# A change to a kernel

A Trainium2 kernel in Tile. Each change is traced through the code before it is run; then its result is given, and at the end why.

## The inputs

From the reference program:

~~~python
D_MODEL = 1024
BATCH = 1
SEQ = 2048
DEPTH = 1
CHUNK = 64
D_POOL = D_MODEL // 2
POOL_WINDOWS = (2, 4, 8, 16)
N_POOL_GROUPS = len(POOL_WINDOWS)
POOL_GROUP_DIM = D_POOL // N_POOL_GROUPS
D_ATTN = D_MODEL - D_POOL
N_HEADS = 8
HEAD_DIM = D_ATTN // N_HEADS
LEFT_CHUNKS = 8
BAND = LEFT_CHUNKS + 1
REL_MAX = 128
REL_MIN = CHUNK - 1
N_REL = REL_MIN + REL_MAX + 1
D_FF = 4 * D_MODEL
D_IN = D_POOL + 3 * D_ATTN
N_MOD = 6
ALPHA = (2.0 * DEPTH) ** 0.25
BETA = (8.0 * DEPTH) ** -0.25
LN_EPS = 1e-5
MASK_VALUE = -1e30
kernel_name = "hybrid_pool_chunkattn_deepnorm_adaln"
_drawn_inputs = setup_inputs
def setup_inputs(seed: int = 0) -> dict:
    key = jax.random.key(seed)
    ks = jax.random.split(key, 16)
    f32 = jnp.float32
    nrm = lambda k, shape, s: jax.random.normal(k, shape, f32) * s
    return {
        "x": nrm(ks[0], (BATCH, SEQ, D_MODEL), 1.0),
        "c": nrm(ks[1], (BATCH, D_MODEL), 1.0),
        "w_ada": nrm(ks[2], (DEPTH, D_MODEL, N_MOD * D_MODEL), 0.1 * D_MODEL ** -0.5),
        "b_ada": nrm(ks[3], (DEPTH, N_MOD * D_MODEL), 0.02),
        "w_in": nrm(ks[4], (DEPTH, D_MODEL, D_IN), D_MODEL ** -0.5),
        "w_pool": nrm(ks[5], (DEPTH, N_POOL_GROUPS, POOL_GROUP_DIM, POOL_GROUP_DIM), POOL_GROUP_DIM ** -0.5),
        "pool_scale": 1.0 + nrm(ks[6], (DEPTH, D_POOL), 0.1),
        "rel_bias": nrm(ks[7], (DEPTH, N_HEADS, N_REL), 0.1),
        "w_out": nrm(ks[8], (DEPTH, D_MODEL, D_MODEL), BETA * D_MODEL ** -0.5),
        "ln1_g": 1.0 + nrm(ks[9], (DEPTH, D_MODEL), 0.02),
        "ln1_b": nrm(ks[10], (DEPTH, D_MODEL), 0.02),
        "w_ff1": nrm(ks[11], (DEPTH, D_MODEL, D_FF), D_MODEL ** -0.5),
        "w_ff2": nrm(ks[12], (DEPTH, D_FF, D_MODEL), BETA * D_FF ** -0.5),
        "ln2_g": 1.0 + nrm(ks[13], (DEPTH, D_MODEL), 0.02),
        "ln2_b": nrm(ks[14], (DEPTH, D_MODEL), 0.02),
    }
def setup_inputs(seed=0):
    import zlib
    import numpy as np
    out = dict(_drawn_inputs(seed))
    spreads = {}
    factors = {'rel_bias': 8.0, 'ln1_g': 2.735, 'ln1_b': 2.763, 'ln2_g': 2.75, 'ln2_b': 2.873}
    for name, (base, spread) in spreads.items():
        noise = np.random.default_rng([zlib.crc32(name.encode()), seed]).standard_normal(out[name].shape)
        drawn = base * np.exp(spread * noise) if base else spread * noise
        out[name] = __import__('jax').numpy.asarray(drawn.astype(out[name].dtype))
    for name, factor in factors.items():
        out[name] = (out[name] * factor).astype(out[name].dtype)
    return out
~~~

## The kernel

This version passes the check below. Parts that the changes do not touch are left out, as marked.

~~~python
from contextlib import ExitStack
import concourse.bass as bass
import concourse.tile as tile
from concourse import mybir
from concourse._compat import with_exitstack
from concourse.masks import make_identity
F32 = mybir.dt.float32
F32R = mybir.dt.float32r
AF = mybir.ActivationFunctionType
ALU = mybir.AluOpType
T, D, H, DH, NF = 2048, 1024, 8, 64, 4096
ALPHA = 2.0 ** 0.25
EPS = 1e-5
WINDOWS = (2, 4, 8, 16)
BIG = 1e30
V_C, V_SH1, V_SC1, V_SH2, V_SC2, V_G, V_B, V_PS, V_CNT = 0, 8, 16, 24, 32, 40, 48, 56, 60
NV = 60 + 64
@with_exitstack
def trunk_layer(ctx: ExitStack, tc: tile.TileContext, xT, x, wada1, wada2, vecs, rows, win, wpT, wout,
                bias, w1, w2, out):
    nc = tc.nc
    PS, DR = bass.MemoryType.PSUM, bass.MemoryType.DRAM
    ctx.enter_context(tc.manual_schedule())
    const = ctx.enter_context(tc.tile_pool(name="const", bufs=1))
    stream = ctx.enter_context(tc.tile_pool(name="stream", bufs=1))
    dram = ctx.enter_context(tc.tile_pool(name="scratch", bufs=1, space=DR))
    yS = [dram.tile([8, 128, 8, 128], F32, name=f"yS{i}") for i in range(2)]
    kS = [dram.tile([64, 2, 512], F32R, name=f"kS{i}") for i in range(8)]
    vS = [dram.tile([128, 4, 2, 128], F32R, name=f"vS{i}") for i in range(4)]
    woS = dram.tile([4, 128, 1024], F32, name="woS")
    gS = [dram.tile([1, 1024], F32, name=f"gS{i}") for i in range(2)]
    hS = dram.tile([128, 8, 1024], F32, name="hS")
    xS = [dram.tile([1024, 1024], F32, name=f"xS{i}") for i in range(2)]
    ident = const.tile([128, 128], F32, name="ident")
    make_identity(nc, ident)
    ones = const.tile([128, 1], F32, name="ones")
    nc.vector.memset(ones, 1.0)
    mhalf = const.tile([128, 1], F32, name="mhalf")
    nc.gpsimd.memset(mhalf, -0.5)
    vec = const.tile([128, NV], F32, name="vec")
    nc.sync.dma_start(vec, vecs)
    mod1 = const.tile([128, 8, 2], F32, name="mod1")
    mods = const.tile([128, 2, 8], F32, name="mods")
    uh = const.tile([128, 4, 16], F32, name="uh")
    nc.gpsimd.memset(uh, 0.0)
    small = ctx.enter_context(tc.tile_pool(name="small", bufs=2))
    def split(hl_h, hl_l, src, low):
        nc.scalar.copy(hl_h, src)
        low.tensor_sub(hl_l, src, hl_h.bitcast(F32))
    class Stream:
        def __init__(self):
            self.items, self.raw, self.hl = [], {}, {}
            self.n_dma = self.n_split = 0
        def add(self, src, low, mul=None, dst=None):
            self.items.append((src, low, mul, dst))
            return len(self.items) - 1
        def dma_to(self, i):
            while self.n_dma <= min(i, len(self.items) - 1):
                r = stream.tile([128, 1024], F32, name="raw", tag="raw", bufs=2)
                nc.sync.dma_start(r, self.items[self.n_dma][0])
                self.raw[self.n_dma] = r
                self.n_dma += 1
        def split_to(self, i):
            for _ in self.split_some(i):
                pass
        def split_some(self, i):
            while self.n_split <= min(i, len(self.items) - 1):
# ... lines 68 to 74 left out
                hl = dst() if dst else stream.tile([128, 2, 1024], F32R, name="hl", tag="hl", bufs=3)
# ... lines 76 to 79 left out
                self.dma_to(j + 2)
        def get(self, i, ahead=2):
            if ahead is not None:
                self.split_to(i + ahead)
            return self.hl.pop(i)
    st = Stream()
    FIRST = ("A0", "V0", "U0")
    ORDER = [["A1", "U1", "A2", "V1", "A3", "U2", "A4", "V2", "A5", "U3", "A6", "V3", "A7"],
# ... lines 88 to 90 left out
    for hf in range(2):
        for name in ORDER[hf]:
            a_items[hf, name] = st.add(win[where[name[0]] + int(name[1])], nc.gpsimd)
    late = {}
    yi = [st.add(yS[t // 8][t % 8].rearrange("p k c -> p (k c)"), nc.vector) for t in range(16)]
# ... lines 96 to 102 left out
                def mul(r, n=n):
                    r3 = r.rearrange("p (k c) -> p k c", k=2)
                    nc.vector.tensor_mul(r3, r3, late["g2"][:, None, n * 512:n * 512 + 512].to_broadcast([128, 2, 512]))
# ... lines 106 to 108 left out
    bigp = tc.tile_pool(name="big", bufs=1, side="right")
    big = bigp.__enter__()
    hT = big.tile([128, 2, 8, 1024], F32R, name="hT", tag="big")
    e = small.tile([128, 8], F32, name="e")
    cs = const.tile([128, 8], F32, name="cs")
# ... lines 114 to 119 left out
    psA = tc.tile_pool(name="psA", bufs=1, space=PS)
    pp = psA.__enter__()
    def dbank():
        return pp.tile([128, 512], F32, name="d", tag="d", bufs=3)
    def wide(tag):
        return pp.tile([128, 1024], F32, name=tag, tag=tag, bufs=1)
    adap = tc.tile_pool(name="ada", bufs=1)
    ada = adap.__enter__()
    NF0 = len(FIRST)
    wf = ada.tile([128, 2, 8, NF0, 128], F32R, name="wf")
    s0 = wide("S")
    first = {(0, 0): s0[:, 0:512], (0, 1): s0[:, 512:1024], (1, 0): dbank(), (1, 1): dbank(), (2, 0): dbank(),
             (2, 1): pp.tile([128, 512], F32, name="pv", tag="pv", bufs=1)}
    ld = {}
    def load0(k):
        wr = ada.tile([128, NF0, 128], F32, name="wr", bufs=3)
        for j, name in enumerate(FIRST):
            nc.sync.dma_start(wr[:, j, :], win[where[name[0]] + int(name[1]), :, k * 128:k * 128 + 128])
        sc = ada.tile([128, 8, 128], F32, name="sc", bufs=3)
        nc.sync.dma_start(sc, wada1[8 + k])
        sh = ada.tile([128, 8, 128], F32, name="sh", bufs=3)
        nc.sync.dma_start(sh, wada1[k])
        xk = ada.tile([128, 1024], F32, name="xk", bufs=3)
        nc.sync.dma_start(xk, xT[k, :, 0:1024])
        ld[k] = (wr, sh, sc, xk)
    def low0(k):
        nc.vector.tensor_sub(hT[:, 1, k, :], ld[k][3], hT[:, 0, k, :].bitcast(F32))
    def dense0(k):
        for c in range(NF0):
            for tb in range(2):
                for i, (a, b) in enumerate(((0, 0), (1, 0), (0, 1))):
                    nc.tensor.matmul(first[c, tb], wf[:, a, k, c, :], hT[:, b, k, tb * 512:tb * 512 + 512],
                                     start=(k == 0 and i == 0), stop=(k == 7 and i == 2))
    def early0(k):
        wr, sh, sc, xk = ld[k]
        nc.gpsimd.tensor_mul(sc, sc, cs[:, :, None].to_broadcast([128, 8, 128]))
        split(wf[:, 0, k], wf[:, 1, k], wr, nc.gpsimd)
# ... lines 157 to 159 left out
    for k in range(8):
# ... lines 161 to 163 left out
        ac = ada.tile([128, 3, 128], F32, name="ac", bufs=2)
# ... lines 165 to 172 left out
        nc.tensor.matmul(pm[:, 0:1], ac[:, 1, :], ones, start=False, stop=True)
        nc.tensor.matmul(pm[:, 1:2], ac[:, 2, :], ones, start=True, stop=True)
        if k:
            low0(k - 1)
            dense0(k - 1)
        if k < 7:
            early0(k + 1)
        nc.vector.tensor_add(mod1[:, k, :], pm[:, 0:2], v1[:, k, :])
        nc.scalar.activation(xk, xk, AF.Identity, bias=mod1[:, k, 0:1], scale=mod1[:, k, 1:2])
        nc.scalar.copy(hT[:, 0, k, :], xk)
    low0(7)
    st.split_to(1)
    dense0(7)
    adap.__exit__(None, None, None)
    attnp = tc.tile_pool(name="attn", bufs=1)
    ap = attnp.__enter__()
    later, clock = [], [0]
    def after(n, f):
        later.append((clock[0] + n, f))
    def tick(n=1):
        clock[0] += n
        while later and later[0][0] <= clock[0]:
            later.pop(0)[1]()
    def flush():
        while later:
            later.pop(0)[1]()
    def xr_tile():
        return ap.tile([128, 512], F32, name="xr", tag="xr", bufs=4)
    def h_pieces(tb):
        c0, cols = 1024 + tb * 512, slice(tb * 512, tb * 512 + 512)
        rs = {}
        def load(k):
            rs[k] = xr_tile()
            nc.sync.dma_start(rs[k], xT[k, :, c0:c0 + 512])
        for k in range(4):
            load(k)
        yield
        for k in range(8):
            r = rs.pop(k)
            nc.gpsimd.tensor_scalar(r, r, mod1[:, k, 1:2], mod1[:, k, 0:1], op0=ALU.mult, op1=ALU.add)
            split(hT[:, 0, k, cols], hT[:, 1, k, cols], r, nc.vector)
            if k + 4 < 8:
                load(k + 4)
            yield
    Qt, Kt, Vt = {}, {}, {}
    def alloc(hf, kind, idx):
        if kind == "A":
            Qt[hf, idx] = ap.tile([128, 1024], F32R, name="q", bufs=2)
            Kt[hf, idx] = kk = ap.tile([128, 2, 1536], F32R, name="k", bufs=2)
            if hf:
                for s in range(2):
                    nc.sync.dma_start(kk[64 * s:64 * s + 64, :, 0:512].bitcast(F32), kS[idx].bitcast(F32))
        elif kind == "V":
            Vt[hf, idx] = vv = ap.tile([128, 12, 2, 128], F32R, name="v", bufs=2)
            if hf:
                nc.sync.dma_start(vv[:, 0:4].bitcast(F32), vS[idx].bitcast(F32))
    def evac(hf, kind, idx, tb, ps, bank):
        cols = slice(tb * 512, tb * 512 + 512)
        if kind == "A":
            q, kk = Qt[hf, idx], Kt[hf, idx]
            kc = slice(512 + tb * 512, 1024 + tb * 512)
            nc.scalar.activation(q[0:64, cols], ps[0:64], AF.Copy, scale=-0.125)
            nc.scalar.copy(kk[64:128, 0, kc], ps[64:128])
            yield
            nc.vector.scalar_tensor_tensor(q[64:128, cols], ps[0:64], -0.125, q[0:64, cols].bitcast(F32),
                                           op0=ALU.mult, op1=ALU.subtract)
            yield
            nc.vector.tensor_sub(kk[64:128, 1, kc], ps[64:128], kk[64:128, 0, kc].bitcast(F32))
            def copy():
                nc.sync.dma_start(kk[0:64, :, kc].bitcast(F32), kk[64:128, :, kc].bitcast(F32))
                if hf == 0 and tb == 1:
                    nc.sync.dma_start(kS[idx].bitcast(F32), kk[64:128, :, kc].bitcast(F32))
            after(12, copy)
        elif kind == "V":
            vv = Vt[hf, idx]
            vt = ap.tile([128, 512], F32, name="vt", bufs=1)
            nc.scalar.copy(vt, ps)
            for _ in range(6):
                yield
            pt = bank()
            for j in range(4):
                nc.tensor.transpose(pt[:, j * 128:j * 128 + 128], vt[:, j * 128:j * 128 + 128], ident)
            o = vv[:, 4 + tb * 4:8 + tb * 4]
            src = pt.rearrange("p (j h d) -> p j h d", j=4, h=2)
            nc.scalar.copy(o[:, :, :, 0:64], src)
            nc.vector.tensor_sub(o[:, :, :, 64:128], src, o[:, :, :, 0:64].bitcast(F32))
            if hf == 0 and tb == 1:
                after(12, lambda: nc.sync.dma_start(vS[idx].bitcast(F32), o.bitcast(F32)))
        else:
            wd = WINDOWS[idx]
            u = ap.tile([128, 528], F32, name="u", bufs=1)
            nc.scalar.copy(u[:, 16:528], ps)
            nc.gpsimd.tensor_copy(u[:, 0:16], uh[:, idx, :])
            nc.gpsimd.tensor_copy(uh[:, idx, :], u[:, 512:528])
            ws = [ap.tile([128, 528], F32, name=f"ws{i}", bufs=1) for i in range(2)]
            cur, lo, sh, i = u, 0, 1, 0
            while sh < wd:
                lo += sh
                nc.gpsimd.tensor_add(ws[i][:, lo:528], cur[:, lo:528], cur[:, lo - sh:528 - sh])
                cur, i, sh = ws[i], 1 - i, 2 * sh
                for _ in range(3):
                    yield
            pl = ws[i][:, 16:528]
            for _ in range(20 - 3 * (idx + 1)):
                yield
            if hf == 0 and tb == 0:
                nc.vector.tensor_mul(cur[:, 16:32], cur[:, 16:32], vec[:, V_CNT + 16 * idx:V_CNT + 16 * idx + 16])
            nc.vector.scalar_tensor_tensor(pl, cur[:, 16:528], 1.0 / wd, u[:, 16:528], op0=ALU.mult,
                                           op1=ALU.subtract)
            after(12, lambda: nc.sync.dma_start(
                yS[hf][tb * 4:tb * 4 + 4, :, idx, :].rearrange("t p c -> p t c"),
                pl.rearrange("p (t c) -> p t c", t=4)))
    def run(g):
        for _ in g:
            pass
    done, pend = set(), []
    def both(c, name):
        for tb in range(2):
            yield from evac(0, name[0], int(name[1]), tb, first[c, tb], dbank)
    for c, name in enumerate(FIRST):
        alloc(0, name[0], int(name[1]))
        g = both(c, name)
        pend.append((g, (0, name)))
    scored, valued = [0], [0]
    def finish_evacs(n=1):
        for p in list(pend):
            if next(p[0], "end") == "end":
                pend.remove(p)
                if p[1]:
                    done.add(p[1])
    def dense():
        for hf in range(2):
            for name in ORDER[hf]:
                kind, idx = name[0], int(name[1])
                while (kind == "A" and scored[0] < 8 * (hf * 8 + idx - 1)) or (
                        kind == "V" and valued[0] < 16 * (hf * 4 + idx - 1)):
                    yield "blocked"
                prep = st.split_some(a_items[hf, name] + 2)
                w = st.get(a_items[hf, name], None).rearrange("p a (k c) -> p a k c", k=8)
                alloc(hf, kind, idx)
                for tb in range(2):
                    side = None
                    if (hf, name) in ((0, "A7"), (1, "A0")) and tb != hf:
                        side = h_pieces(hf)
                        next(side)
                    ps = dbank()
                    n = 0
                    for k in range(8):
                        if side and tb == 0:
                            next(side, None)
                        for a, b in ((0, 0), (0, 1), (1, 0)):
                            nc.tensor.matmul(ps, w[:, a, k, :], hT[:, b, k, tb * 512:tb * 512 + 512],
                                             start=(n == 0), stop=(n == 23))
                            n += 1
                            yield
                        if tb == 0 and k in (2, 4, 6):
                            next(prep, None)
                        if side and tb == 1:
                            next(side, None)
                    pend.append((evac(hf, kind, idx, tb, ps, dbank), (hf, name) if tb else None))
                run(prep)
    dn = dense()
    def step(n):
        for i in range(n):
            tick()
            finish_evacs()
            got = next(dn, "end")
            if got == "end":
                while pend:
                    finish_evacs()
                tick(n)
                next(wop, None)
                return 0
            if got == "blocked":
                return n - i
        return 0
    def ensure(hf, name):
        while (hf, name) not in done:
            step(1)
    def extras():
        xa_tile = lambda: ap.tile([128, 1024], F32, name="xa", tag="xa", bufs=1)
        jobs = []
        def ada_job(v, what, k, n, box):
            def load():
                box[k, n] = xr_tile()
                c = v * 1024 + n * 512
                nc.sync.dma_start(box[k, n], wada2[k, :, c:c + 512])
            def work():
                if (k, n) == (0, 0):
                    box["xa"] = xa_tile()
                xa, r = box["xa"][:, n * 512:n * 512 + 512], box.pop((k, n))
                if k == 0:
                    nc.vector.tensor_scalar(xa, r, cs[:, 0:1], None, op0=ALU.mult)
                else:
                    nc.vector.scalar_tensor_tensor(xa, r, cs[:, k:k + 1], xa, op0=ALU.mult, op1=ALU.add)
            return load, work
        def row_job(gi, n, box):
            def load():
                box["b", n] = xr_tile()
                nc.sync.dma_start(box["b", n][0:1, :], rows[gi:gi + 1, n * 512:n * 512 + 512])
            def work():
                ps, xa = dbank(), box["xa"][:, n * 512:n * 512 + 512]
                nc.tensor.matmul(ps[0:1, :], ones, xa, start=True, stop=True)
                nc.vector.scalar_tensor_tensor(xa[0:1], ps[0:1, :], 1.0, box.pop(("b", n))[0:1, :], op0=ALU.add,
                                               op1=ALU.add)
                after(8, lambda: nc.sync.dma_start(gS[gi][:, n * 512:n * 512 + 512], xa[0:1]))
            return load, work
        def col_job(m, vb, box):
            def work():
                ps, xa = dbank(), box["xa"]
                for j in range(8):
                    nc.tensor.matmul(ps[:, j:j + 1], xa[:, j * 128:j * 128 + 128], ones, start=True, stop=True)
                nc.vector.scalar_tensor_tensor(mods[:, m, :], ps[:, 0:8], float(m), vec[:, vb:vb + 8],
                                               op0=ALU.add, op1=ALU.add)
            return (lambda: None), work
        def pool_job(g, n, box):
            def load():
                box[g, n] = xr_tile()
                nc.sync.dma_start(box[g, n], wout[g, :, n * 512:n * 512 + 512])
                if n == 0:
                    box["wp", g] = ap.tile([128, 128], F32, name="wp", bufs=2)
                    nc.sync.dma_start(box["wp", g], wpT[g])
            def work():
                if n == 0:
                    box["o"] = xa_tile()
                r = box.pop((g, n))
                nc.gpsimd.tensor_scalar(r, r, vec[:, V_PS + g:V_PS + g + 1], 1.0, op0=ALU.mult, op1=ALU.mult)
                ps, o = dbank(), box["o"][:, n * 512:n * 512 + 512]
                nc.tensor.matmul(ps, box["wp", g], r, start=True, stop=True)
                nc.scalar.copy(o, ps)
                after(8, lambda: nc.sync.dma_start(woS[g, :, n * 512:n * 512 + 512], o))
            return load, work
        for v, what in enumerate(("g1", "sh2", "sc2", "g2")):
            box = {}
            for k in range(8):
                for n in range(2):
                    jobs.append(ada_job(v, what, k, n, box))
            if what[0] == "g":
                for n in range(2):
                    jobs.append(row_job(0 if what == "g1" else 1, n, box))
            else:
                jobs.append(col_job(0 if what == "sh2" else 1, V_SH2 if what == "sh2" else V_SC2, box))
        box = {}
        for g in range(4):
            for n in range(2):
                jobs.append(pool_job(g, n, box))
        for i in range(len(jobs) + 2):
            if i < len(jobs):
                jobs[i][0]()
            if i >= 2:
                jobs[i - 2][1]()
            yield
    ex = extras()
    units = [(hf, h, i) for hf in range(2) for h in range(8) for i in range(8)]
    PTt = ap.tile([128, 2, 6, 256], F32R, name="PT")
    for a in range(2):
        nc.gpsimd.memset(PTt[:, a, 5, 0:128].bitcast(F32), 0.0)
        nc.gpsimd.memset(PTt[:, a, 0, 128:256].bitcast(F32), 0.0)
    biases, P, ysb = {}, {}, {}
    def load_bias(hf, h):
        b = ap.tile([128, 640], F32, name="bias", bufs=2)
        nc.sync.dma_start(b, bias[h])
        biases[hf, h] = b
    def prepare_bias(hf, h):
        b = biases[hf, h]
        nc.gpsimd.tensor_scalar(b, b, -1.0, 1.0, op0=ALU.mult, op1=ALU.mult)
        nc.gpsimd.memset(b[0:64, 576:640], BIG)
        nc.gpsimd.memset(b[64:128, 0:64], BIG)
    def scores(n):
        hf, h, i = units[n]
# ... lines 443 to 445 left out
        S = pp.tile([128, 1024], F32, name="S", tag="S", bufs=1)
        np_ = 2 if w > 512 else 1
        wp = w // np_
# ... lines 449 to 453 left out
        s = ap.tile([128, 640], F32, name="s", bufs=4)
        m = small.tile([128, 2], F32, name="m", bufs=4)
# ... lines 456 to 461 left out
    def normalise(n):
        s, m, nk = P[n]
        nc.vector.reciprocal(m[:, 1:2], m[:, 1:2])
        nc.gpsimd.tensor_scalar(s[:, 0:nk * 128], s[:, 0:nk * 128], m[:, 1:2], 1.0, op0=ALU.mult, op1=ALU.mult)
    def transposes(n):
        hf, h, i = units[n]
        s, m, nk = P.pop(n)
        e = i % 2
        t = pp.tile([128, 1024], F32, name="T", tag="T", bufs=1)
        for j in range(nk):
            nc.tensor.transpose(t[:, j * 128:j * 128 + 128], s[:, j * 128:j * 128 + 128], ident)
        return t, e, nk
    def probs(t, e, nk):
        lo = e + 5 - nk
        src = t[:, 0:nk * 128].rearrange("p (j q) -> p j q", j=nk)
        oh = PTt[:, 0, lo:lo + nk, e * 128:e * 128 + 128]
        ol = PTt[:, 1, lo:lo + nk, e * 128:e * 128 + 128]
        nc.scalar.copy(oh, src)
        nc.vector.tensor_sub(ol, src, oh.bitcast(F32))
    def values(n):
        hf, h, i = units[n]
        gi = hf * 8 + i
        lo = 4 - min(gi, 4)
        pv = pp.tile([128, 256], F32, name="pv", tag="pv", bufs=1)
# ... lines 486 to 493 left out
    def combine(n, pv):
        hf, h, i = units[n]
        if i == 0:
            ysb[hf, h] = ap.tile([64, 1024], F32, name="y", bufs=1)
        yl = ap.tile([64, 256], F32, name="yl", bufs=1)
        y = ysb[hf, h]
        nc.scalar.copy(yl, pv[64:128])
        nc.vector.tensor_add(y[:, i * 128:i * 128 + 256], pv[0:64], yl)
        if i == 6:
            def store():
                nc.sync.dma_start(yS[hf][:, (h % 2) * 64:(h % 2) * 64 + 64, 4 + h // 2, :].rearrange("t p c -> p t c"),
                                  y.rearrange("p (t c) -> p t c", t=8))
            after(12, store)
    def wo_pieces():
        run(ex)
        wo = big.tile([128, 2, 8, 1024], F32R, name="wo", tag="big")
        box["wo"] = wo
        r1 = ap.tile([128, 1024], F32, name="xa", tag="xa", bufs=1)
        nc.sync.dma_start(r1, gS[0].to_broadcast([128, 1024]))
        rs = {}
        def load(i):
            k, n = divmod(i, 2)
            rs[i] = xr_tile()
            nc.sync.dma_start(rs[i], (woS[k] if k < 4 else wout[k])[:, n * 512:n * 512 + 512])
        for i in range(4):
            load(i)
        yield
        for i in range(16):
            k, n = divmod(i, 2)
            r, cols = rs.pop(i), slice(n * 512, n * 512 + 512)
            nc.vector.tensor_mul(r, r, r1[:, cols])
            split(wo[:, 0, k, cols], wo[:, 1, k, cols], r, nc.vector if n else nc.gpsimd)
            if i + 4 < 16:
                load(i + 4)
            if n:
                yield
    box = {}
    wop = wo_pieces()
    NU = len(units)
    QUOTA = [(15 * 48) / 64.0, (14 * 48) / 61.0]
# ... lines 534 to 537 left out
    LA = 3
    debt = 0.0
    for n in range(-LA, NU + 2):
        m = n + LA
        if m < NU:
            hf, h, i = units[m]
            if i == 0:
                ensure(hf, f"A{h}")
                flush()
            if i == 3 and m + 5 < NU:
                load_bias(*units[m + 5][:2])
            if i == 5 and m + 3 < NU:
                prepare_bias(*units[m + 3][:2])
            scores(m)
            scored[0] = m + 1
        if 0 <= m - 1 < NU:
            normalise(m - 1)
        if n < 0:
            step(4)
            continue
        debt += QUOTA[0 if n < 64 else 1]
        quota = min(int(debt), 16)
        debt -= quota
        debt += step(quota // 2)
        t = transposes(n) if n < NU else None
        pv = None
        if 2 <= n and n % 2 == 0:
            hf, h, i = units[n - 2]
            if i == 0:
                ensure(hf, f"V{h // 2}")
            pv = values(n - 2)
            valued[0] = n
        if t:
            probs(*t)
        if pv is not None:
            combine(n - 2, pv)
        if n < NU:
            debt += step(quota - quota // 2)
            if n < 57 or n > 66:
                next(ex, None)
    flush()
    run(wop)
    wo = box["wo"]
    attnp.__exit__(None, None, None)
    h2p = ctx.enter_context(tc.tile_pool(name="h2", bufs=1))
    h2 = h2p.tile([128, 2, 8, 1024], F32R, name="h2")
    rowp = ctx.enter_context(tc.tile_pool(name="rows", bufs=1))
    def row(src, name):
        r = rowp.tile([128, 1024], F32, name=name, tag=name)
        nc.sync.dma_start(r, src.to_broadcast([128, 1024]))
        return r
    ln = ctx.enter_context(tc.tile_pool(name="ln", bufs=1))
    xt = {}
    def load_x(t):
        xt[t] = ln.tile([128, 1024], F32, name="xt", bufs=2)
        nc.sync.dma_start(xt[t], x[t * 128:t * 128 + 128, :])
# ... lines 594 to 599 left out
    a2 = const.tile([128, 8], F32, name="a2")
    b2 = const.tile([128, 8], F32, name="b2")
    nc.vector.tensor_mul(a2, vec[:, V_G:V_G + 8], mods[:, 1, :])
    nc.vector.tensor_mul(b2, vec[:, V_B:V_B + 8], mods[:, 1, :])
    nc.vector.tensor_add(b2, b2, mods[:, 0, :])
    def norm(z, n):
        s6 = small.tile([128, 2, 6], F32, name="s6", bufs=3)
        for i in range(2):
            nc.vector.bn_stats(s6[:, i, :], z[:, i * 512:i * 512 + 512])
        mv = small.tile([128, 4], F32, name="mv", bufs=3)
        nc.vector.bn_aggr(mv[:, 0:2], s6)
        nc.gpsimd.tensor_scalar(mv[:, 1:2], mv[:, 1:2], EPS, 1.0, op0=ALU.add, op1=ALU.mult)
        nc.gpsimd.tensor_tensor(mv[:, 2:3], mv[:, 1:2], mhalf, op=ALU.pow)
        nc.gpsimd.tensor_scalar(mv[:, 3:4], mv[:, 0:1], mv[:, 2:3], -1.0, op0=ALU.mult, op1=ALU.mult)
        nc.scalar.activation(n, z, AF.Identity, bias=mv[:, 3:4], scale=mv[:, 2:3])
    n_tiles = {}
    def ln1_tail(t):
        n = n_tiles.pop(t)
        pt = pp.tile([128, 1024], F32, name="T", tag=("T", "S")[t % 2], bufs=1)
        for k in range(8):
            nc.tensor.transpose(pt[:, k * 128:k * 128 + 128], n[:, k * 128:k * 128 + 128], ident)
        h = ln.tile([128, 8, 128], F32, name="h", bufs=1)
        nc.vector.tensor_mul(h, pt.rearrange("p (k c) -> p k c", k=8), a2[:, :, None].to_broadcast([128, 8, 128]))
        nc.vector.tensor_add(h, h, b2[:, :, None].to_broadcast([128, 8, 128]))
        if t < 8:
            cols = slice(t * 128, t * 128 + 128)
            split(h2[:, 0, :, cols], h2[:, 1, :, cols], h, nc.vector)
        else:
            nc.sync.dma_start(hS[:, :, (t - 8) * 128:(t - 7) * 128], h)
        nc.gpsimd.tensor_mul(n, n, ag)
        nc.gpsimd.tensor_add(n, n, ab)
        nc.sync.dma_start(xS[t // 8][(t % 8) * 128:(t % 8) * 128 + 128, :], n)
    def wout_half(t, n, k, yc, ps):
        cols = slice(n * 512, n * 512 + 512)
        for i, (a, b) in enumerate(((0, 0), (0, 1), (1, 0))):
            nc.tensor.matmul(ps, yc[:, a, k, :], wo[:, b, k, cols], start=(k == 0 and i == 0), stop=(k == 7 and i == 2))
    def residual(t, n, ps):
        cols = slice(n * 512, n * 512 + 512)
        z = xt[t]
        nc.vector.scalar_tensor_tensor(z[:, cols], z[:, cols], ALPHA, ps, op0=ALU.mult, op1=ALU.add)
    def ln1_head(t):
        n_tiles[t] = ln.tile([128, 1024], F32, name="n", bufs=2)
        norm(xt.pop(t), n_tiles[t])
        if t + 2 < 16:
            load_x(t + 2)
    y2 = [st.get(yi[t], 1 - t).rearrange("p a (k c) -> p a k c", k=8) for t in range(2)]
    ps2 = {(t, n): dbank() if (t, n) != (1, 1) else pp.tile([128, 512], F32, name="pv", tag="pv", bufs=1)
           for t in range(2) for n in range(2)}
    for k in range(8):
        for t in range(2):
            for n in range(2):
                wout_half(t, n, k, y2[t], ps2[t, n])
    for t in range(2):
        for n in range(2):
            residual(t, n, ps2[t, n])
        ln1_head(t)
    for t in range(2, 16):
        yc = st.get(yi[t]).rearrange("p a (k c) -> p a k c", k=8)
        for n in range(2):
            ps = dbank()
            for k in range(8):
                wout_half(t, n, k, yc, ps)
            if n == 0:
                if t == 2:
                    ln1_tail(0)
                ln1_tail(t - 1)
            residual(t, n, ps)
        ln1_head(t)
        if t == 12:
            late["g2"] = row(gS[1], "r0")
    late["h2"] = h2
    ln1_tail(15)
    psA.__exit__(None, None, None)
    bigp.__exit__(None, None, None)
    ffp = ctx.enter_context(tc.tile_pool(name="ff", bufs=1, side="right"))
    psp = ctx.enter_context(tc.tile_pool(name="psF", bufs=1, space=PS))
    l2g = row(rows[4:5], "r1")
    l2b = row(rows[5:6], "r2")
    def fbank():
        return psp.tile([128, 512], F32, name="f", tag="f", bufs=8)
    fT = ffp.tile([128, 2, 4, 1024], F32R, name="fT")
    acc = ffp.tile([128, 8, 1024], F32, name="acc")
    todo = []
    def background():
        if todo:
            todo.pop(0)()
    def load_acc(b, t):
        nc.sync.dma_start(acc[:, t, :], xS[b][t * 128:t * 128 + 128, :])
    outs, lns = {}, {}
    def stats(t, z, halves=(0, 1)):
        if 0 in halves:
            lns[t] = (small.tile([128, 2, 6], F32, name="s6", bufs=3), small.tile([128, 4], F32, name="mv", bufs=3))
        s6, mv = lns[t]
        for i in halves:
            nc.vector.bn_stats(s6[:, i, :], z[:, i * 512:i * 512 + 512])
        if 1 in halves:
            nc.vector.bn_aggr(mv[:, 0:2], s6)
            nc.gpsimd.tensor_scalar(mv[:, 1:2], mv[:, 1:2], EPS, 1.0, op0=ALU.add, op1=ALU.mult)
            nc.gpsimd.tensor_tensor(mv[:, 2:3], mv[:, 1:2], mhalf, op=ALU.pow)
    def ln2(t):
        mv = lns.pop(t)[1]
        outs[t] = n = ln.tile([128, 1024], F32, name="n", bufs=2)
        nc.vector.scalar_tensor_tensor(n, acc[:, t, :], mv[:, 0:1], l2g, op0=ALU.subtract, op1=ALU.mult)
        nc.vector.scalar_tensor_tensor(n, n, mv[:, 2:3], l2b, op0=ALU.mult, op1=ALU.add)
    def put(b, t):
        nc.sync.dma_start(out[b * 1024 + t * 128:b * 1024 + t * 128 + 128, :], outs.pop(t))
    def ff2(b, c, bank, t, n, j, w):
        for k in range(2):
            tk = slice(t * 128, t * 128 + 128)
            for i, (p, q) in enumerate(((0, 0), (0, 1), (1, 0))):
                nc.tensor.matmul(bank, fT[:, p, 2 * j + k, tk], w[:, q, k, :],
                                 start=(j == 0 and k == 0 and i == 0), stop=(j == 1 and k == 1 and i == 2))
    def add(t, n, bank):
        cols = slice(n * 512, n * 512 + 512)
        nc.vector.tensor_add(acc[:, t, cols], acc[:, t, cols], bank)
    hr = {}
    def load_h(k):
        hr[k] = ln.tile([128, 1024], F32, name="xt", bufs=2)
        nc.sync.dma_start(hr[k], hS[:, k, :])
    def split_h(k):
        split(h2[:, 0, k, :], h2[:, 1, k, :], hr.pop(k), nc.vector)
        if k + 2 < 8:
            load_h(k + 2)
    for t in range(8):
        load_acc(0, t)
    for b in range(2):
        for c in range(8):
            for f in range(4):
                w = st.get(f_items[b, c, "1", f]).rearrange("p a (k c) -> p a k c", k=8)
                for tb in range(2):
                    cols = slice(tb * 512, tb * 512 + 512)
                    ps = fbank()
                    i = 0
                    for k in range(8):
                        for p, q in ((0, 0), (0, 1), (1, 0)):
                            nc.tensor.matmul(ps, w[:, p, k, :], h2[:, q, k, cols], start=(i == 0), stop=(i == 23))
                            i += 1
                    r = ln.tile([128, 512], F32, name="r", bufs=3)
                    nc.scalar.activation(r, ps, AF.Relu)
                    nc.gpsimd.tensor_mul(r, r, r)
                    split(fT[:, 0, f, cols], fT[:, 1, f, cols], r, nc.vector)
                    background()
                    if f == 3:
                        background()
            if (b, c) != (1, 7):
# ... lines 745 to 747 left out
                for n in range(2):
                    banks = [fbank() for _ in range(8)]
                    for j in range(2):
                        w = st.get(f_items[b, c, "2", 2 * n + j]).rearrange("p a (k c) -> p a k c", k=2)
                        for k in range(2):
                            for t in range(8):
                                tk = slice(t * 128, t * 128 + 128)
                                for i, (p, q) in enumerate(((0, 0), (0, 1), (1, 0))):
                                    nc.tensor.matmul(banks[t], fT[:, p, 2 * j + k, tk], w[:, q, k, :],
                                                     start=(j == 0 and k == 0 and i == 0),
# ... lines 758 to 763 left out
                    def back(t):
                        def go():
                            if t < 8:
                                stats(t, acc[:, t, :])
                            if 1 <= t <= 8:
                                ln2(t - 1)
                            if t >= 2:
                                load_acc(1, t - 2)
                                put(0, t - 2)
                        return go
# ... lines 774 to 786 left out
_OUT = (2048, 1024)
def kernel(x, c, w_ada, b_ada, w_in, w_pool, pool_scale, rel_bias, w_out, ln1_g, ln1_b, w_ff1, w_ff2,
# ... lines 789 to 799 left out
    tiles = lambda w, n: w.reshape(8, 128, n, 128).transpose(2, 1, 0, 3).reshape(n, 128, 1024)
# ... lines 801 to 826 left out
    args = [nc.dram_tensor(f"in_{n}_dram", v.shape, F32, kind="ExternalInput").ap() for n, v in arrays.items()]
    args.append(nc.dram_tensor("out_0_dram", _OUT, F32, kind="ExternalOutput").ap())
# ... lines 829 to 833 left out
~~~

## The check

Each version is built for the chip and then run in the instruction-level simulator with its race detector on. The run must end, and the outputs must be finite and agree with the reference within bounds. A version can fail by a data race, a semaphore race, a deadlock, NaN or inf, wrong values, a read of memory that it has not written, or a refusal by the build. The simulator fills memory that was never written with NaN and refuses most reads of bytes that still belong to an earlier tile. Tile gives a tile its slot at its first write; tiles of one tag take their slots in the order in which the code first writes them, while other ready work may be reordered; a deadlock over slots is found when the kernel is built.

## Change 1, to the kernel above

~~~diff
--- before.py
+++ after.py
@@ -247,7 +247,7 @@
             vv = Vt[hf, idx]
             vt = ap.tile([128, 512], F32, name="vt", bufs=1)
             nc.scalar.copy(vt, ps)
-            for _ in range(6):
+            for _ in range(9):
                 yield
             pt = bank()
             for j in range(4):
@@ -338,10 +338,9 @@
             finish_evacs()
             got = next(dn, "end")
             if got == "end":
-                while pend:
+                for _ in range(n - i):
                     finish_evacs()
-                tick(n)
-                next(wop, None)
+                    tick()
                 return 0
             if got == "blocked":
                 return n - i
@@ -349,7 +348,7 @@
     def ensure(hf, name):
         while (hf, name) not in done:
             step(1)
-    def extras():
+    def extras(part):
         xa_tile = lambda: ap.tile([128, 1024], F32, name="xa", tag="xa", bufs=1)
         jobs = []
         def ada_job(v, what, k, n, box):
@@ -392,17 +391,20 @@
                 if n == 0:
                     box["wp", g] = ap.tile([128, 128], F32, name="wp", bufs=2)
                     nc.sync.dma_start(box["wp", g], wpT[g])
+            def scale():
+                r = box[g, n]
+                nc.gpsimd.tensor_scalar(r, r, vec[:, V_PS + g:V_PS + g + 1], 1.0, op0=ALU.mult, op1=ALU.mult)
             def work():
                 if n == 0:
                     box["o"] = xa_tile()
-                r = box.pop((g, n))
-                nc.gpsimd.tensor_scalar(r, r, vec[:, V_PS + g:V_PS + g + 1], 1.0, op0=ALU.mult, op1=ALU.mult)
                 ps, o = dbank(), box["o"][:, n * 512:n * 512 + 512]
-                nc.tensor.matmul(ps, box["wp", g], r, start=True, stop=True)
+                nc.tensor.matmul(ps, box["wp", g], box.pop((g, n)), start=True, stop=True)
                 nc.scalar.copy(o, ps)
                 after(8, lambda: nc.sync.dma_start(woS[g, :, n * 512:n * 512 + 512], o))
-            return load, work
+            return (load, scale), ((lambda: None), work)
         for v, what in enumerate(("g1", "sh2", "sc2", "g2")):
+            if v // 2 != part:
+                continue
             box = {}
             for k in range(8):
                 for n in range(2):
@@ -413,16 +415,17 @@
             else:
                 jobs.append(col_job(0 if what == "sh2" else 1, V_SH2 if what == "sh2" else V_SC2, box))
         box = {}
-        for g in range(4):
-            for n in range(2):
-                jobs.append(pool_job(g, n, box))
+        if part == 0:
+            for g in range(4):
+                for n in range(2):
+                    jobs += pool_job(g, n, box)
         for i in range(len(jobs) + 2):
             if i < len(jobs):
                 jobs[i][0]()
             if i >= 2:
                 jobs[i - 2][1]()
             yield
-    ex = extras()
+    ex = [extras(0), extras(1)]
     units = [(hf, h, i) for hf in range(2) for h in range(8) for i in range(8)]
     PTt = ap.tile([128, 2, 6, 256], F32R, name="PT")
     for a in range(2):
@@ -505,7 +508,7 @@
                                   y.rearrange("p (t c) -> p t c", t=8))
             after(12, store)
     def wo_pieces():
-        run(ex)
+        run(ex[1])
         wo = big.tile([128, 2, 8, 1024], F32R, name="wo", tag="big")
         box["wo"] = wo
         r1 = ap.tile([128, 1024], F32, name="xa", tag="xa", bufs=1)
@@ -573,11 +576,33 @@
             combine(n - 2, pv)
         if n < NU:
             debt += step(quota - quota // 2)
-            if n < 57 or n > 66:
-                next(ex, None)
+        if n >= NU - 2:
+            next(wop)
+            if n == 50:
+                run(ex[0])
+            if n < 50:
+                next(ex[0], None)
+            elif n >= 68:
+                next(ex[1], None)
+    while pend:
+        finish_evacs()
     flush()
+    def wout_half(t, n, k, yc, ps):
+        cols = slice(n * 512, n * 512 + 512)
+        for i, (a, b) in enumerate(((0, 0), (0, 1), (1, 0))):
+            nc.tensor.matmul(ps, yc[:, a, k, :], wo[:, b, k, cols], start=(k == 0 and i == 0), stop=(k == 7 and i == 2))
+    st.split_to(yi[1])
+    y2 = [st.get(yi[t], None).rearrange("p a (k c) -> p a k c", k=8) for t in range(2)]
+    ps2 = {(t, n): dbank() if (t, n) != (1, 1) else pp.tile([128, 512], F32, name="pv", tag="pv", bufs=1)
+           for t in range(2) for n in range(2)}
+    wo = box["wo"]
+    st.split_to(yi[2])
+    for k in range(8):
+        next(wop, None)
+        for t in range(2):
+            for n in range(2):
+                wout_half(t, n, k, y2[t], ps2[t, n])
     run(wop)
-    wo = box["wo"]
     attnp.__exit__(None, None, None)
     h2p = ctx.enter_context(tc.tile_pool(name="h2", bufs=1))
     h2 = h2p.tile([128, 2, 8, 1024], F32R, name="h2")
@@ -629,54 +654,47 @@
         nc.gpsimd.tensor_mul(n, n, ag)
         nc.gpsimd.tensor_add(n, n, ab)
         nc.sync.dma_start(xS[t // 8][(t % 8) * 128:(t % 8) * 128 + 128, :], n)
-    def wout_half(t, n, k, yc, ps):
-        cols = slice(n * 512, n * 512 + 512)
-        for i, (a, b) in enumerate(((0, 0), (0, 1), (1, 0))):
-            nc.tensor.matmul(ps, yc[:, a, k, :], wo[:, b, k, cols], start=(k == 0 and i == 0), stop=(k == 7 and i == 2))
     def residual(t, n, ps):
         cols = slice(n * 512, n * 512 + 512)
         z = xt[t]
         nc.vector.scalar_tensor_tensor(z[:, cols], z[:, cols], ALPHA, ps, op0=ALU.mult, op1=ALU.add)
     def ln1_head(t):
-        n_tiles[t] = ln.tile([128, 1024], F32, name="n", bufs=2)
+        n_tiles[t] = ln.tile([128, 1024], F32, name="n", bufs=3)
         norm(xt.pop(t), n_tiles[t])
         if t + 2 < 16:
             load_x(t + 2)
-    y2 = [st.get(yi[t], 1 - t).rearrange("p a (k c) -> p a k c", k=8) for t in range(2)]
-    ps2 = {(t, n): dbank() if (t, n) != (1, 1) else pp.tile([128, 512], F32, name="pv", tag="pv", bufs=1)
-           for t in range(2) for n in range(2)}
-    for k in range(8):
-        for t in range(2):
-            for n in range(2):
-                wout_half(t, n, k, y2[t], ps2[t, n])
     for t in range(2):
         for n in range(2):
             residual(t, n, ps2[t, n])
         ln1_head(t)
+    late["h2"] = h2
     for t in range(2, 16):
         yc = st.get(yi[t]).rearrange("p a (k c) -> p a k c", k=8)
+        both = wide("S") if t == 2 else None
         for n in range(2):
-            ps = dbank()
+            ps = both[:, n * 512:n * 512 + 512] if both is not None else dbank()
             for k in range(8):
                 wout_half(t, n, k, yc, ps)
-            if n == 0:
-                if t == 2:
+            if n == 0 and t > 2:
+                if t == 3:
                     ln1_tail(0)
+                    ln1_tail(1)
                 ln1_tail(t - 1)
-            residual(t, n, ps)
+            if t != 2:
+                residual(t, n, ps)
+        if t == 2:
+            residual(2, 0, both[:, 0:512])
+            residual(2, 1, both[:, 512:1024])
         ln1_head(t)
         if t == 12:
             late["g2"] = row(gS[1], "r0")
-    late["h2"] = h2
-    ln1_tail(15)
-    psA.__exit__(None, None, None)
     bigp.__exit__(None, None, None)
     ffp = ctx.enter_context(tc.tile_pool(name="ff", bufs=1, side="right"))
-    psp = ctx.enter_context(tc.tile_pool(name="psF", bufs=1, space=PS))
+    psF = {}
     l2g = row(rows[4:5], "r1")
     l2b = row(rows[5:6], "r2")
     def fbank():
-        return psp.tile([128, 512], F32, name="f", tag="f", bufs=8)
+        return psF["p"].tile([128, 512], F32, name="f", tag="f", bufs=8)
     fT = ffp.tile([128, 2, 4, 1024], F32R, name="fT")
     acc = ffp.tile([128, 8, 1024], F32, name="acc")
     todo = []
@@ -698,7 +716,7 @@
             nc.gpsimd.tensor_tensor(mv[:, 2:3], mv[:, 1:2], mhalf, op=ALU.pow)
     def ln2(t):
         mv = lns.pop(t)[1]
-        outs[t] = n = ln.tile([128, 1024], F32, name="n", bufs=2)
+        outs[t] = n = ln.tile([128, 1024], F32, name="n", bufs=3)
         nc.vector.scalar_tensor_tensor(n, acc[:, t, :], mv[:, 0:1], l2g, op0=ALU.subtract, op1=ALU.mult)
         nc.vector.scalar_tensor_tensor(n, n, mv[:, 2:3], l2b, op0=ALU.mult, op1=ALU.add)
     def put(b, t):
@@ -728,7 +746,7 @@
                 w = st.get(f_items[b, c, "1", f]).rearrange("p a (k c) -> p a k c", k=8)
                 for tb in range(2):
                     cols = slice(tb * 512, tb * 512 + 512)
-                    ps = fbank()
+                    ps = fbank() if psF else dbank()
                     i = 0
                     for k in range(8):
                         for p, q in ((0, 0), (0, 1), (1, 0)):
@@ -738,6 +756,10 @@
                     nc.scalar.activation(r, ps, AF.Relu)
                     nc.gpsimd.tensor_mul(r, r, r)
                     split(fT[:, 0, f, cols], fT[:, 1, f, cols], r, nc.vector)
+                    if not psF:
+                        ln1_tail(15)
+                        psA.__exit__(None, None, None)
+                        psF["p"] = ctx.enter_context(tc.tile_pool(name="psF", bufs=1, space=PS))
                     background()
                     if f == 3:
                         background()
~~~

### Trace

1. Hunks in order.
 - `evac` V branch: 6 yields become 9 before the `pt` bank (tag "d").
 - `step`: when `dn` has ended, it does up to `n - i` rounds of `finish_evacs`/`tick`, and no longer calls `next(wop, None)`.
 - `extras(part)`: part 0 holds g1, sh2 and the pool jobs; part 1 holds sc2 and g2. It touches tags "xr" (4), "xa" (1), "wp" (2), "d" (3) and the DRAM tiles `gS`, `woS`.
 - `pool_job`: the scaling moves to its own `scale` job, and each pool job becomes two list entries.
 - `ex` becomes a list of two generators.
 - `wo_pieces`: `run(ex[1])` replaces `run(ex)`.
 - Main loop: the `next(ex...)` lines and a `next(wop)` get new conditions.
 - After the loop: `pend` is drained, then the first two w_out tiles run interleaved with `wop`.
 - LN1 part: "n" gets 3 slots, tile 2 uses `wide("S")`, and tails are delayed.
 - FF part: `psF` opens after the first FF1 bank, and `ln1_tail(15)` moves there.

2. V evacuation. `vt` has one slot; the copy writes it and four transposes read it nine yields later. The next V item is at least one 48-matmul half-item away (24 yields per `tb`), so nine rounds finish before the next `vt`. This closes with `ps = dbank()` being reached only once per 24 yields.

3. `pool_job` order. `jobs +=` adds `(load, scale)` and `(noop, work)`. Entry j runs `load` at trip j and `scale` at j+2; entry j+1 runs `work` at j+3. So `scale` reads a loaded `box[g, n]`, and `work` pops it one trip after scaling. `scale` is a GpSimd op on SBUF operands with a `[128,1]` scalar, and the matmul writes one 2 KiB bank. The internal order is sound whenever the generator is advanced.

4. Who advances the generators? A generator body in Python does nothing until `next` or `run`. The lines are:
`if n >= NU - 2:` / `next(wop)` / `if n == 50:` / `run(ex[0])` / `if n < 50:` / `next(ex[0], None)` / `elif n >= 68:` / `next(ex[1], None)`.
The last three tests are indented under the first. `units` has 2·8·8 = 128 entries, so `NU` = 128 and the outer test needs n ≥ 126. The loop is `range(-3, 130)`.
 - n = -3..-1: `continue` leaves before these lines.
 - n = 0: 0 ≥ 126 is false; neither generator moves.
 - n = 50: false; `run(ex[0])` is not reached.
 - n = 68: false; `ex[1]` does not move.
 - n = 126: true; `next(wop)` runs, n == 50 and n < 50 are false, and n ≥ 68 calls `next(ex[1], None)` on an already finished generator.
 - n = 127, 128, 129: the same.
Thus `ex[0]` is never advanced in this loop.

5. Does another line advance `ex[0]`? `wo_pieces` has `run(ex[1])` only. After the loop come `flush()`, `next(wop, None)` and `run(wop)`; `flush` runs only callbacks already appended by `after`. `step` no longer touches either. No printed line advances `ex[0]`, and the lines left out are unchanged code, from before `ex` was split in two.

6. What is then unwritten?
 - `gS[0]`: its only printed writer is `nc.sync.dma_start(gS[gi][:, ...], xa[0:1])` with gi = 0, in the g1 row jobs of part 0.
 - `woS`: its only printed writer is the callback in `pool_job.work`, part 0.
 - `mods[:, 0, :]`: written by `col_job(0, ...)` for sh2, part 0.
The readers remain. At n = 126 `wo_pieces` issues `nc.sync.dma_start(r1, gS[0].to_broadcast([128, 1024]))`, then `load(i)` with k < 4 reads `woS[k]`. Later `nc.vector.tensor_add(b2, b2, mods[:, 0, :])` reads the sh2 column. `gS[0]` and `woS` are whole DRAM tiles without a single write, so no schedule can put bytes there first. This is a certain read of memory never written.

7. A second question at the same place: the first `next(wop)` runs all of `ex[1]` in one go, with no `tick`. Its g2 row jobs append `after(8, ...)` stores of `xa[0:1]` to `gS[1]`. Directly after, `r1` takes tag "xa" (one slot) and is written by a sync DMA before those stores are issued in code order. The old `xa` is released only after its readers, so in strict code order `r1` would wait for stores that stand behind it. If other ready work is moved up, the stores go first and this clears. It is a possible slot deadlock, dependent on the order; the read of `gS[0]` belongs to the same DMA and fails on every order.

8. Is `hT` free when `wo` takes tag "big" at its first write, n = 127? Dense work is 13 items in the first list; with 16 in the second half that is 29·48 = 1392 yields. The supply is at least 12 + 720 + 61·11.02 ≈ 1404 by n = 124, barring blocked debt. So it is plausibly ended, and `big` hands over after the last reader. It does not alter step 6.

9. Remaining places.
 - `wide("S")` for t = 2 takes two banks after the last `scores`, and each half is one bank with its own accumulation group; both residuals come after both groups, so no reader meets the PE in those banks.
 - "n" with 3 slots: at t = 3 tiles 0, 1, 2 are live, and the tails free them before `ln1_head(3)`.
 - `psA` closes after the first FF1 bank's Relu and `ln1_tail(15)`, before any `fbank()`. `ln1_tail(15)` takes tag "S".
 - The early w_out matmuls for k read `wo` pieces: before the loop `wop` has been advanced at n = 126..129, four times, and each k calls `next` once more, so the writing of piece k is ahead of k. The order is sound, though the contents come from unwritten DRAM.

10. Weighing. The certain fault is that part 0 of `extras` is never run, so the DMA into `r1` reads `gS[0]`, which nothing wrote, followed by `woS` and `mods[:, 0, :]`. The slot cycle on "xa" sits at the same DMA but depends on ordering. NaN in `wo` would be a consequence of the same unwritten read. The forecast is failure by a read of never-written memory, with a deadlock as the next most likely form.

Verdict before the run: it reads memory that it has not written, or goes out of bounds (chance of passing: 2 in 100).

### Result

The version deadlocked.

~~~text
DeadlockException: Deadlock detected!
Tile xa_6248 (needed by I-6249, InstDMACopy from kernel.py::515) is waiting for a slot of tag 'xa' (without tag= or offset=, a tile's tag is its name) of pool 'attn' (bufs=1); all of that tag's slots are held by xa_6194.
If the tiles on a line above must be live at the same time, raise bufs= for their tag or give some of them another tag.
  line 851, in kernel: with tile.TileContext(nc) as tc:
~~~

## Trying a fix

Steps 4 and 7 found it: `xa_6248`, written by `I-6249` (line 515), is `r1`; `xa_6194` is the g2 tile, whose `gS[1]` stores still wait in `later`. The misplaced `if n >= NU - 2:` is the fault; both generators must advance inside `if n < NU:`, before `next(wop)`.

~~~diff
--- before.py
+++ after.py
@@ -577,6 +577,4 @@
         if n < NU:
             debt += step(quota - quota // 2)
-        if n >= NU - 2:
-            next(wop)
             if n == 50:
                 run(ex[0])
@@ -585,4 +583,6 @@
             elif n >= 68:
                 next(ex[1], None)
+        if n >= NU - 2:
+            next(wop)
     while pend:
         finish_evacs()
~~~

Part 0 has 51 entries and 53 trips, so it ends at n = 50; part 1 has 37 trips and ends at n = 104. Ticks then issue the `gS[1]` stores long before `r1` at n = 126, and `gS[0]`, `woS` and `mods[:, 0, :]` are written. The remaining risks are `h_pieces` sharing tag "xr" near n = 51, the space for the third "n" slot, and the late PSUM handover, which the deadlock may have hidden; none looks likely to fail. Chance of passing: 86 in 100.

The patched version passed the check.

The run confirms that with both generators advanced before `next(wop)` the build orders everything and the outputs agree; it was not run on a chip. The patch cures the fault and gives up no part of the change. It does not test the `gS[0]` read alone. Placing `h_pieces` near n = 51 leans on left-out lines 534 to 537. `run(ex[1])` in `wo_pieces` still has no `flush()` behind it, safe only while `ex[1]` ends early.

## Why change 1 failed

A slot is held until its tile's last access, here a read, and a reader that is still a callback in `later` is issued only at a `tick` or `flush`; where the tag has one slot and `manual_schedule` keeps each engine in code order, a new first write placed before that on the same engine (here `nc.sync`, for `r1` and for the `gS[1]` stores) waits for code behind it. The rule comes from the message together with `bufs=1` and `manual_schedule`. Before the change the 80 trips of `ex` ended near n = 89, with many ticks left before `run(ex)`.

On a chip. The build stops while the instructions are being ordered, so no program exists and nothing reaches a chip.

The trace in hindsight. Step 7 found the cycle but set it aside: "If other ready work is moved up, the stores go first and this clears." That assumed a reordering nobody had checked. The kernel prints `ctx.enter_context(tc.manual_schedule())`, which speaks for code order, and the stores enter the program only at a later `tick` or `flush`, behind the write of `r1`. The message shows that the build did not move them ahead of it. Step 10 then ranked the unwritten `gS[0]` first. A slot deadlock is found at the build, before the simulator can see any read, so the unwritten read could not come first. For the same reason step 7 is wrong that the read of `gS[0]` "fails on every order": in code order the build stops and the read is never run.

Steps 4 to 6 are right about the code: `ex[0]` is never advanced, so `gS[0]`, `woS` and `mods[:, 0, :]` lack writers. No run showed that second fault. The patched version does not have it, since the same moved lines finish part 0 at n = 50.

Step 2 calls 48 matmuls a half-item; a half has 24. In step 9 the first of the four `next` calls runs `ex[1]` and issues loads but writes no piece, so three pieces are written before the k loop; its conclusion stands.

To carry over. When a change drains a generator in one go just before another tile takes the same one-slot tag, check whether the old tile's last readers are still deferred callbacks; if they are issued only after the new tile's first write, the build can deadlock before any unwritten read is met.
